# A change to a kernel

A Trainium2 kernel in raw Bass. Each change is traced through the code before it is run; then its result is given, and at the end why.

## The inputs

From the reference program:

~~~python
D_MODEL = 2048
BATCH = 1
SEQ = 512
DEPTH = 1
DEC_BATCH = 1
DEC_SEQ = 32
PAST_LEN = 512
CHUNK = 64
RMS_EPS = 1e-6
GDN_HEADS = 8
GDN_HEAD_DIM = 128
GDN_WIDTH = GDN_HEADS * GDN_HEAD_DIM
GDN_CONV = 4
GDN_CONV_DIM = 3 * GDN_WIDTH
DIFF_HEADS = 8
DIFF_HEAD_DIM = 64
DIFF_V_DIM = 2 * DIFF_HEAD_DIM
DIFF_QK_WIDTH = DIFF_HEADS * 2 * DIFF_HEAD_DIM
DIFF_WIDTH = DIFF_HEADS * DIFF_V_DIM
ATTN_BLOCK = 128
MEM_TOKENS = 256
MEM_HEADS = 4
MEM_HEAD_DIM = D_MODEL // MEM_HEADS
PEER_HEADS = 8
PEER_N_KEYS = 128
PEER_EXPERTS = PEER_N_KEYS * PEER_N_KEYS
PEER_TOPK = 16
PEER_QUERY_DIM = 256
PEER_HALF = PEER_QUERY_DIM // 2
PEER_BLOCK = 128
IN_SIZES = (GDN_CONV_DIM, GDN_WIDTH, GDN_HEADS, GDN_HEADS, DIFF_QK_WIDTH, DIFF_QK_WIDTH, DIFF_WIDTH, D_MODEL, D_MODEL)
IN_COLS = sum(IN_SIZES)
kernel_name = 'hybrid_stream_gdn_diffattn_peer_step'
~~~

The reference program's inputs, by name, type and shape:

~~~text
x_prompt: float32 [1, 512, 2048]
x_sample: float32 [1, 32, 2048]
cache_diff_k: float32 [1, 1, 512, 8, 128]
cache_diff_v: float32 [1, 1, 512, 8, 128]
state_gdn: float32 [1, 1, 8, 128, 128]
state_conv: float32 [1, 1, 3, 3072]
cache_mem_k: float32 [1, 1, 256, 4, 512]
cache_mem_v: float32 [1, 1, 256, 4, 512]
mem_prompt: float32 [1, 256, 2048]
norm_mix_g: float32 [1, 2048]
w_in: float32 [1, 2048, 11280]
gdn_conv_w: float32 [1, 4, 3072]
gdn_a_log: float32 [1, 8]
gdn_dt_bias: float32 [1, 8]
gdn_norm_g: float32 [1, 128]
diff_lambda_q1: float32 [1, 64]
diff_lambda_k1: float32 [1, 64]
diff_lambda_q2: float32 [1, 64]
diff_lambda_k2: float32 [1, 64]
diff_subln_g: float32 [1, 128]
w_branch_a: float32 [1, 1024, 2048]
w_branch_b: float32 [1, 1024, 2048]
w_out: float32 [1, 2048, 2048]
norm_cross_g: float32 [1, 2048]
norm_mem_g: float32 [1, 2048]
w_mq: float32 [1, 2048, 2048]
w_mk: float32 [1, 2048, 2048]
w_mv: float32 [1, 2048, 2048]
w_mo: float32 [1, 2048, 2048]
norm_ffn_g: float32 [1, 2048]
peer_w_q: float32 [1, 2048, 2048]
peer_sub_keys: float32 [1, 8, 2, 128, 128]
peer_u: float32 [1, 16384, 2048]
peer_v: float32 [1, 16384, 2048]
final_norm_g: float32 [2048]
~~~

## The kernel

This version passes the check below. Parts that the changes do not touch are left out, as marked.

~~~python
from contextlib import ExitStack
import numpy as np
import concourse.bass as bass
from concourse import mybir
F32 = mybir.dt.float32
F32R = mybir.dt.float32r
U32 = mybir.dt.uint32
ACT = mybir.ActivationFunctionType
ALU = mybir.AluOpType
AX = mybir.AxisListType
P = 128
D = 2048
KD = D // P
NP_, NS = 512, 32
NT = NP_ + NS
HN = NT // 2
MEM = 256
HEADS = 8
DH = 128
CH = 64
NCH = NP_ // CH
NPAD = NP_ + CH
LEVELS = 6
MH, MD = 4, 512
EPS = 1e-6
NKEY = 128
TOPK = 16
QT = 5
R = 4
TAIL = 128
ND = NT - TAIL
Q_AT = (0, 128, 256, ND, 384)
Q_TAIL = 3
GT = 32
NGT = ND // GT
QUAD = 4
LAM_INIT = 0.2
T_MV, T_MK, T_GDN, T_FILL = 0, 16, 32, 64
T_MERGE, T_OUT, T_MQ, T_MO, T_PQ = 120, 136, 152, 168, 184
N_STREAM = T_PQ
N_FILL, F_GATE = T_MERGE - T_FILL, 24
F_TILE, F_HALF, F_SLOTS = 2 * KD, KD, 4
GDN_FILL = {"c_qb": 8, "c_kv": 16, "d_gu": 4, "d_a": 26, "d_r": (8, 7, 7, 7, 7), "a_x": 4, "d_rr": 9,
            "a_vn": 5, "a_o": 4}
ATT_FILL = {"vt": 4, "a": (8, 11, 13, 16, 15), "aT": 2, "obs": 3}
GDN_UNITS, ATT_UNITS = 128, 80
# ... lines 47 to 50 left out
N_WEIGHTS = T_PQ + 16
E_ROWS, E_V, E_END = 32, 16 + 128, 16 + 128 + 128
N_BLOCKS = NKEY // 8
ROW_B, ROW_C = 16, 24
ROW_D = ROW_C + 4 * NGT
CONST = {}
# ... lines 57 to 61 left out
N_CONST = _n
SMALL = {}
# ... lines 64 to 69 left out
N_SMALL = _n
def program(nc, t):
    with ExitStack() as ctx:
        def sem(name):
            return ctx.enter_context(nc.semaphore(name))
        base = -(-nc.sbuf_base // 32) * 32
        ring = ctx.enter_context(nc.sbuf_tensor("ring", [P, R, D], F32))
        H = ctx.enter_context(nc.sbuf_tensor("H", [P, KD, NT], F32))
        BIG = 2 * KD * NT
        OAB_N = HEADS * NPAD + HEADS * NT
        arena = ctx.enter_context(nc.sbuf_tensor("arena", [P, BIG + OAB_N], F32))
        TMP_N = 7680
        tmp = ctx.enter_context(nc.sbuf_tensor("tmp", [P, TMP_N], F32))
        const = ctx.enter_context(nc.sbuf_tensor("const", [P, N_CONST], F32))
        small = ctx.enter_context(nc.sbuf_tensor("small", [P, N_SMALL], F32))
        lamb = ctx.enter_context(nc.sbuf_tensor("lamb", [P, 8], F32))
        psum = ctx.enter_context(nc.psum_tensor("psum", [P, 8, 512], F32))
        def view(buf, start, *shape):
            n = int(np.prod(shape))
            v = buf[:, start:start + n]
            if len(shape) == 2:
                v = v.rearrange("p (a b) -> p a b", a=shape[0])
            if len(shape) == 3:
                v = v.rearrange("p (a b c) -> p a b c", a=shape[0], b=shape[1])
            return v, start + n
        def cst(name, rows=P):
            o, w = CONST[name]
            return const[0:rows, o:o + w]
        def sml(name):
            o, w = SMALL[name]
            return small[:, o:o + w]
# ... lines 101 to 105 left out
        X, _ = view(arena, 0, KD, NT)
        M, _ = view(arena, KD * NT, KD, NT)
        QKV, qkv_end = view(arena, 0, 3 * HEADS, NPAD)
        OA, _ = view(arena, BIG, HEADS, NPAD)
        OB, _ = view(arena, BIG + HEADS * NPAD, HEADS, NT)
        OC, _ = view(arena, BIG, KD, NT)
# ... lines 112 to 126 left out
        NORMS = ["mem", "mix", "cross", "ffn", "final"]
        def norm_halves(name):
            return [(0, MEM)] if name == "mem" else [(0, HN), (HN, HN)]
        def norm_act(act, name, src, dst):
            m = NORMS.index(name)
            for c in range(4):
                nc.scalar.activation(dst[:, 4 * c:4 * c + 4, :], src[:, 4 * c:4 * c + 4, :],
                                     ACT.Square).then_inc(sq_ready, 1)
            act.wait_ge(ss_ready, m + 1)
            halves = norm_halves(name)
            nc.scalar.activation(root[:, 0:len(halves), 0:halves[0][1]],
                                 psum[:, 4:4 + len(halves), 0:halves[0][1]],
                                 ACT.Sqrt, bias=eps, scale=1.0 / D).then_inc(root_ready, 1)
        def norm_pe(pe, name, dst):
            m = NORMS.index(name)
            for c in range(4):
                pe.wait_ge(sq_ready, 4 * m + c + 1)
                for k in range(4 * c, 4 * c + 4):
                    for b, (o, w) in enumerate(norm_halves(name)):
                        mm = nc.tensor.matmul(psum[:, 4 + b, 0:w], ones, dst[:, k, o:o + w],
                                              start=(k == 0), stop=(k == KD - 1))
            mm.then_inc(ss_ready, 1)
        def norm_dve(dve, name, src, dst, gain, quarter=None):
            m = NORMS.index(name)
            dve.wait_ge(root_ready, m + 1)
# ... lines 152 to 164 left out
        def freed(tile):
            return tile - (N_FILL if tile >= T_MERGE else 0) - 2 - T_MK + 1
# ... lines 167 to 179 left out
        def done(off, i=None, per=None):
            off -= N_FILL if off >= T_MERGE else 0
            return off + 1 if i is None else i * per + (off + 1)
# ... lines 183 to 190 left out
        BG = arena[0:64, a_end:a_end + NPAD]
# ... lines 192 to 228 left out
        def hc(ap, w=CH):
            return ap.rearrange("p (h c) -> p h c", c=w)
        def bW(rows):
            return psum[0:rows, 6:8, :].rearrange("p b (h c) -> p (b h) c", c=DH)
# ... lines 233 to 272 left out
        def hregion(start, a, b):
            return view(H[:, :, :].rearrange("p a b -> p (a b)"), start, a, b)
# ... lines 275 to 289 left out
        AT_RING, AT_H, AT_X = 0, R * D, R * D + KD * NT
        AT_M = AT_X + KD * NT
        AT_OAB = AT_M + KD * NT
        AT_TMP = AT_OAB + OAB_N
        def placed(name, offset, shape, dt=F32R):
            v = nc.alloc_sbuf_tensor_at(name, [P] + list(shape), dt, offset=base + 4 * offset)
            return v[tuple(slice(None) for _ in range(1 + len(shape)))]
        def as_f32(ap):
            return ap.bitcast(F32)
        e_raw = [ring[:, b, :] for b in range(R)]
        e_lo = [placed(f"e_lo{b}", AT_RING + b * D, [D]) for b in range(R)]
        e_hi = [placed(f"e_hi{b}", AT_X + b * D, [D]) for b in range(2)]
# ... lines 302 to 316 left out
        last, e = view(arena, e, 1, NKEY)
        last = last[:, 0, :]
# ... lines 319 to 329 left out
        tiu = ctx.enter_context(nc.sbuf_tensor("tiu", [P, QT, 2 * TOPK], U32))
        selu = ctx.enter_context(nc.sbuf_tensor("selu", [P, 3, QT, TOPK], U32))
        eidx = ctx.enter_context(nc.sbuf_tensor("eidx", [P, P], U32))
        pk = {n: sem("peer_" + n) for n in
              "keys_in qs s sev top gexp sl slT slTe eq g gev gfree hTp hTe idx".split()}
        x_saved, x_back = sem("x_saved"), sem("x_back")
        hid, e = view(tmp, 0, 2, ND)
        slotT, e = view(tmp, e, 3, 4 * P)
        OH = []
# ... lines 339 to 344 left out
        CQ = QUAD * ND
        c_hi = [placed(f"c_hi{b}", AT_TMP + 2 * ND + 2 * b * CQ, [QUAD, ND]) for b in range(2)]
        c_lo = [placed(f"c_lo{b}", AT_TMP + 2 * ND + (2 * b + 1) * CQ, [QUAD, ND]) for b in range(2)]
        assert 2 * ND + 4 * CQ <= TMP_N
        hidv = [view(arena, BIG + 2 * b * CQ, QUAD, ND)[0] for b in range(2)]
        gatv = [view(arena, BIG + (2 * b + 1) * CQ, NGT, QUAD * GT)[0] for b in range(2)]
        assert 4 * CQ <= OAB_N
        pick_v = [view(arena, KD * NT + b * D, 1, D)[0][:, 0, :] for b in range(4)]
        Y = H[:, :, :]
        Z = M
        e_in = [sem(f"e_in{b}") for b in range(R)]
        e_rounded, e_split, e_end = sem("e_rounded"), sem("e_split"), sem("e_end")
        h_made, h_rounded, h_split = sem("h_made"), sem("h_rounded"), sem("h_split")
        q_free, hid_free, hid_ready = sem("q_free"), sem("hid_free"), sem("hid_ready")
# ... lines 359 to 361 left out
        hidv_in, gatv_in = [sem(f"hidv_in{b}") for b in range(2)], [sem(f"gatv_in{b}") for b in range(2)]
        c_ready, c_rounded, c_split = sem("c_ready"), sem("c_rounded"), sem("c_split")
        y_full, y_free, y_out = sem("y_full"), sem("y_free"), sem("y_out")
        def upto(count, reg=None, per=0):
            return count if reg is None else reg * per + count
        def tail_slots(r):
            if r < ROW_C:
                return range(0)
            if r < ROW_D:
                return range((r - ROW_C) * 3 // 2, (r - ROW_C + 1) * 3 // 2)
            done = 6 * NGT
            return range(min(TAIL, done + (r - ROW_D) * 6 // 5), min(TAIL, done + (r - ROW_D + 1) * 6 // 5))
        def tail_two(r):
            return [*tail_slots(r), *tail_slots(r + 1)]
        ROW_DOTS = max(r for r in range(NKEY) if len(tail_slots(r)))
        block = ctx.enter_context(nc.Block())
        @block.sync
        def _(sp):
# ... lines 380 to 386 left out
            def next_tile(i, k):
                return t["weights"][bass.ds(i * R + k, 1)].rearrange("o p n -> p (o n)")
            with sp.Fori(1, T_FILL // R + 1) as i:
                for k in range(R):
                    sp.wait_ge(tile_done, i * R + (k - R + 1))
                    sp.dma_start(ring[:, k, :], next_tile(i, k)).then_inc(w_full[k], 16)
            for tile in range(T_FILL + R, T_MERGE + R):
                sp.wait_ge(fill_full, 2 * (tile - R - T_FILL + 1))
                sp.dma_start(ring[:, tile % R, :], t["weights"][tile]).then_inc(w_full[tile % R], 16)
            with sp.Fori(T_MERGE // R + 1, N_STREAM // R) as i:
                for k in range(R):
                    sp.wait_ge(tile_done, i * R + (k - R + 1 - N_FILL))
                    sp.dma_start(ring[:, k, :], next_tile(i, k)).then_inc(w_full[k], 16)
            def load(n, src, reg=None, per=0):
                if reg is None and n < R:
                    sp.wait_ge(tile_done, N_STREAM - N_FILL - R + n + 1)
                else:
                    sp.wait_ge(e_end, upto(n - R + 1, reg, per))
                sp.dma_start(e_raw[n % R], src).then_inc(e_in[n % R], 16)
            def queries_and_rows(reg=None):
                for j in range(2):
                    query = t["weights"][T_PQ + j] if reg is None else \
                        t["weights"][bass.ds(reg * 2 + (T_PQ + j), 1)].rearrange("o p n -> p (o n)")
                    row = t["uT"][j] if reg is None else \
                        t["uT"][bass.ds(reg * 2 + j, 1)].rearrange("o p n -> p (o n)")
                    load(2 * j, query, reg, 4)
                    load(2 * j + 1, row, reg, 4)
            queries_and_rows()
            with sp.Fori(1, ROW_B // 2) as i:
                queries_and_rows(i)
            for r in range(ROW_B, NKEY - 8):
                load(r + 16, t["uT"][r])
            for b in range(2):
                sp.wait_ge(g_out[b], 16 * ((NGT + 1 - b) // 2))
            def load_quad(k):
                b = k % 2
                sp.wait_ge(hid_out[1], 16 * (QUAD // 2) * (k + 1))
                sp.wait_ge(hid_out[0], 16 * (QUAD // 2) * (k + 1))
                if k >= 2:
                    sp.wait_ge(c_split, k - 1)
                sp.dma_start(hidv[b], t["hid"][QUAD * k:QUAD * k + QUAD].rearrange("r p n -> p r n"))\
                    .then_inc(hidv_in[b], 16)
                sp.dma_start(gatv[b], t["gates"][:, :, QUAD * k:QUAD * k + QUAD, :].rearrange("t p r n -> p t (r n)"))\
                    .then_inc(gatv_in[b], 16)
            for k in range(2):
                load_quad(k)
            for r in range(NKEY - 8, NKEY):
                load(r + 16, t["uT"][r])
            for B in range(N_BLOCKS):
                for half in range(2):
                    for p in range(4):
                        m = 4 * B + p
                        cols = slice(half * D // 2, (half + 1) * D // 2)
                        n = E_V + 8 * B + 4 * half + p
                        sp.wait_ge(e_end, n - R + 1)
                        sp.dma_start(e_raw[n % R].rearrange("p (r n) -> p r n", r=2),
                                     t["v"][2 * m:2 * m + 2, :, cols].rearrange("r p n -> p r n"))\
                            .then_inc(e_in[n % R], 16)
                    if B < N_BLOCKS - 1:
                        load_quad(2 * B + 2 + half)
            sp.wait_ge(norm_ready, len(NORMS))
            sp.dma_start(t["y"], Z).then_inc(y_out, 16)
            sp.wait_ge(y_out, 16)
        @block.gpsimd
        def _(pool):
            nc.gpsimd.memset(xp[:, :, 0:3], 0.0).then_inc(zeroed, 1)
            for g in range(4):
                pool.wait_ge(staged, g + 1)
                pool.dma_start(t["mem_v"][:, :, g * 512:(g + 1) * 512], stage[g % 2]).then_inc(stage_out[g % 2], 16)
            for k in range(KD):
                pool.wait_ge(staged, 4 + k + 1)
                pool.dma_start(t["mem_k"][k], stage[k % 2][:, 0, 0:MEM]).then_inc(stage_out[k % 2], 16)
            pool.wait_ge(norm_ready, 2)
            nc.gpsimd.memset(QKV[:, :, NT:NPAD], 0.0)
            nc.gpsimd.memset(OA[:, :, NT:NPAD], 0.0)
            nc.gpsimd.memset(BG, 0.0)
            pool.drain().then_inc(zeroed, 1)
            pool.wait_ge(ba_done, 1)
            nc.gpsimd.memset(Sp, 0.0).then_inc(zeroed, 1)
            pool.wait_ge(conv_done, 3 * HEADS)
            pool.wait_ge(qk_done, HEADS)
            pool.dma_start(t["conv_state"], conv_out).then_inc(outs, 16)
            pool.wait_ge(s["d_s"], NCH)
            pool.dma_start(t["state_p"], Sp).then_inc(outs, 16)
            pool.wait_ge(outs, 32)
            pool.dma_start(Sp, t["state_in"]).then_inc(state_in, 16)
            pool.wait_ge(s["d_s"], NCH + 1)
            pool.dma_start(t["state_s"], Sp).then_inc(outs, 16)
            def rows_of(h):
                for j, src in enumerate((t["q_rows"], t["k_rows"], t["v_rows"])):
                    pool.dma_start(rows[h % 2][:, j, :], src[h]).then_inc(rows_in[h % 2], 16)
            def cache_of(h):
                pool.dma_start(kc, t["cache_k"][h]).then_inc(at["cache_in"], 16)
                pool.dma_start(vc, t["cache_v"][h]).then_inc(at["cache_in"], 16)
# ... lines 481 to 497 left out
            pool.dma_start(X, t["xT"]).then_inc(x_again, 16)
            with pool.Fori(0, KD // 2) as i:
                for b in range(2):
                    src = t["gate_in"][:, bass.ds(i * 2 + b, 1)].rearrange("g o p n -> p (g o) n")
                    pool.wait_ge(merged, i * 2 + (b + 1))
                    pool.dma_start(gate2[b], src).then_inc(gate_in[b], 16)
            for b in range(2):
                pool.wait_ge(stage_out[b], 16 * 10)
            with pool.Fori(0, MH) as h:
                srcs = [t["mem_k"][bass.ds(h * 4, 4)].rearrange("c p n -> p c n"),
                        t["cmem_k"][bass.ds(h * 4, 4)].rearrange("c p n -> p c n"),
                        t["mem_v"][:, :, bass.ds(h * MD, MD)],
                        t["cmem_v"][:, :, bass.ds(h * MD, MD)]]
                pool.wait_ge(ca["qfree"], h + 1)
                for dst, src in zip((mkp, mks, mvp, mvs), srcs):
                    pool.dma_start(dst, src).then_inc(ca_kv, 16)
            pool.wait_ge(x_done, 2)
            pool.dma_start(t["x_mid"], X).then_inc(x_saved, 16)
# ... lines 516 to 518 left out
            def save_hid(r, reg=None, per=0):
                dst = t["hid"][r] if reg is None else \
                    t["hid"][bass.ds(reg * per + r, 1)].rearrange("o p n -> p (o n)")
                pool.wait_ge(hid_ready, upto(r + 1, reg, per))
                pool.dma_start(dst, hid[:, r % 2, :]).then_inc(hid_out[r % 2], 16)
            with pool.Fori(0, ROW_C // 2) as i:
                for q in range(2):
                    save_hid(q, i, 2)
            pool.wait_ge(pk["idx"], 1)
            def take_u(k):
                if k >= 2:
                    pool.wait_ge(dotted, k - 1)
                pool.indirect_dma_start(pick_u[k % 2], None, t["u"], bass.IndirectOffsetOnAxis(eidx[:, k:k + 1], 0))\
                    .then_inc(u_picked[k % 2], 16)
            for r in range(ROW_C, NKEY):
                for k in tail_slots(r + 1) if r > ROW_C else tail_two(r):
                    take_u(k)
                save_hid(r)
                if r < ROW_D and r % 4 == 3:
                    g = (r - ROW_C) // 4
                    pool.wait_ge(pk["gev"], g + 1)
                    pool.dma_start(t["gates"][g], Gs[g % 2]).then_inc(g_out[g % 2], 16)
            pool.wait_ge(e_end, E_V)
            pool.dma_start(Y, t["x_mid"]).then_inc(x_back, 16)
            experts = t["v"].rearrange("r p n -> (r p) n")
            for k in range(TAIL):
# ... lines 545 to 549 left out
        def _(pe):
            pe.wait_ge(consts_in, 32)
            def wait_first(semaphore, value):
                pe.wait_ge(semaphore, value)
                pe.sem_inc(pe_turn, 1)
# ... lines 555 to 597 left out
            def fill(u, units):
                for u in range(u, u + units):
# ... lines 600 to 603 left out
                    if k == 0 and half >= 2:
                        pe.wait_ge(fill_free, half - 1)
                    b = half % 2
                    mm = nc.tensor.matmul(psum[:, b, 0:HN], ring[:, tile % R, k * P:(k + 1) * P],
# ... lines 608 to 611 left out
            def gdn_block(c, u):
# ... lines 613 to 680 left out
                pe.wait_ge(s["a_o"], one)
                nc.tensor.matmul(bG, ones, sqo, start=True, stop=True).then_inc(s["p_oss"], 1)
                return u
            pe.wait_ge(qk_done, HEADS)
# ... lines 685 to 807 left out
            pe.wait_ge(ca["oev"], 2 + 16)
            with pe.Fori(0, 4) as i:
                for k in range(4):
                    gemm_tile(pe, (i, 4, T_MO + k), OC)
            norm_pe(pe, "ffn", H)
            for k in range(KD):
                if k % 4 == 0:
                    pe.wait_ge(h_made, k // 4 + 1)
                mm = nc.tensor.transpose(psum[:, 4 + k // 4, (k % 4) * P:(k % 4 + 1) * P], H[:, k, ND:NT], ident)
                if k % 4 == 3:
                    mm.then_inc(pk["hTp"], 1)
            def split_products(n, c):
                w_hi, w_lo = e_hi[n % 2][:, c * P:(c + 1) * P], e_lo[n % R][:, c * P:(c + 1) * P]
                return (w_hi, h_hi), (w_hi, h_lo), (w_lo, h_hi)
            def query_tile(n, j, reg):
                pe.wait_ge(e_split, upto(n + 1, reg, 4))
                pe.wait_ge(q_free, upto(j + 1, reg, 2))
                for c in range(KD):
                    if reg is None and j == 0 and c % 4 == 0:
                        pe.wait_ge(h_split, c // 4 + 1)
                    for i, (w, h) in enumerate(split_products(n, c)):
                        for b in range(2):
                            mm = nc.tensor.matmul(psum[:, b, 0:HN], w, h[:, c, b * HN:(b + 1) * HN],
                                                  start=(c == 0 and i == 0), stop=(c == KD - 1 and i == 2))
                mm.then_inc(e_end, 1)
            def row_tile(n, r, reg=None, per=0, rows=0):
                pe.wait_ge(e_split, upto(n + 1, reg, per))
                pe.wait_ge(hid_free, upto(r + 1, reg, rows))
                for c in range(KD):
                    for i, (w, h) in enumerate(split_products(n, c)):
                        mm = nc.tensor.matmul(psum[:, 2 + r % 2, 0:ND], w, h[:, c, 0:ND],
                                              start=(c == 0 and i == 0), stop=(c == KD - 1 and i == 2))
                mm.then_inc(e_end, 1)
            def scores(j, reg):
                key = skT[:, j, :] if reg is None else skT[:, bass.ds(reg * 2 + j, 1), :].rearrange("p o n -> p (o n)")
                pe.wait_ge(pk["qs"], upto(j + 1, reg, 2))
                pe.wait_ge(pk["sev"], upto(j + 1, reg, 2))
                for q in range(QT):
                    rows = P if q < 4 else NS
                    out = psum[0:rows, 4 + 2 * j + q // 4, (q % 4) * P:(q % 4 + 1) * P]
                    mm = nc.tensor.matmul(out, qps[:, j, Q_AT[q]:Q_AT[q] + rows], key, start=True, stop=True)
                mm.then_inc(pk["s"], 1)
            def queries_and_rows(reg=None):
                for j in range(2):
                    query_tile(2 * j, j, reg)
                    row_tile(2 * j + 1, j, reg, 4, 2)
                    if reg is None and j == 0:
                        pe.wait_ge(pk["keys_in"], 16)
                        pe.wait_ge(pk["hTe"], 4)
                    scores(j, reg)
            queries_and_rows()
            with pe.Fori(1, ROW_B // 2) as i:
                queries_and_rows(i)
            for r in range(ROW_B, ROW_C):
                row_tile(r + 16, r)
                if r == ROW_C - 3:
                    pe.wait_ge(pk["sl"], 1)
                    for j in range(3):
                        for b, q in enumerate((0, 1, 2, 4)):
                            mm = nc.tensor.transpose(psum[:, 4 + j, b * P:(b + 1) * P], slots[:, j, q, :], ident)
                    mm.then_inc(pk["slT"], 1)
            def gate_step(step, reg=None):
                pe.wait_ge(pk["eq"], upto(step + 1, reg, 16))
                pe.wait_ge(pk["gfree"], upto(step + 1, reg, 16))
                for n in range(4):
                    mm = nc.tensor.matmul(psum[:, 4 + step % 4, n * P:(n + 1) * P], OH[step % 2][:, 1, n],
                                          OH[step % 2][:, 0, n], start=True, stop=True)
                mm.then_inc(pk["g"], 1)
            with pe.Fori(0, NGT // 2) as i:
                for q in range(8):
                    row_tile(ROW_C + q + 16, ROW_C + q, i, 8, 8)
                    for g in range(2):
                        gate_step(2 * q + g, i)
            for r in range(ROW_D - 4, ROW_D):
                row_tile(r + 16, r)
                for g in range(2):
                    gate_step(2 * (r - ROW_C) + g)
            with pe.Fori(0, (NKEY - ROW_D) // 4) as i:
                for q in range(4):
                    row_tile(ROW_D + q + 16, ROW_D + q, i, 4, 4)
            pe.wait_ge(pk["gfree"], 8 * NGT + 4)
            pe.wait_ge(hid_free, NKEY + 2)
            pe.sem_inc(y_free, 8)
            def pair_tile(half, p, reg):
                n = E_V + 4 * half + p
                quad = p // 2
                pe.wait_ge(e_split, upto(n + 1, reg, 8))
                if half == 0 and p % 2 == 0:
                    pe.wait_ge(c_split, upto(quad + 1, reg, 2))
                for d in range(8):
                    if p == 0:
                        pe.wait_ge(y_free, upto(8 * half + d + 1, reg, 16))
                    for r in range(2):
                        cols = slice((r * 8 + d) * P, (r * 8 + d + 1) * P)
                        w_hi, w_lo = e_hi[n % 2][:, cols], e_lo[n % R][:, cols]
                        for j, (w, c) in enumerate(((w_hi, c_hi), (w_hi, c_lo), (w_lo, c_hi))):
                            mm = nc.tensor.matmul(psum[:, d, 0:ND], w, c[quad][:, 2 * (p % 2) + r, :],
                                                  start=(p == 0 and r == 0 and j == 0),
                                                  stop=(p == 3 and r == 1 and j == 2))
                    if p == 3:
                        mm.then_inc(y_full, 1)
                if p == 3:
                    pe.drain().then_inc(e_end, 1)
                else:
                    mm.then_inc(e_end, 1)
            with pe.Fori(0, N_BLOCKS) as i:
                for half in range(2):
                    for p in range(4):
                        pair_tile(half, p, i)
            pe.wait_ge(tail_sum, TAIL)
            pe.wait_ge(y_free, 16 * N_BLOCKS + 4)
            for k in range(KD):
                mm = nc.tensor.transpose(psum[:, k // 4, (k % 4) * P:(k % 4 + 1) * P], ytok[:, k * P:(k + 1) * P],
                                         ident)
                if k % 4 == 3:
                    mm.then_inc(tail_T, 1)
            pe.wait_ge(y_free, 16 * N_BLOCKS + 8)
            norm_pe(pe, "final", Z)
        @block.scalar
        def _(act):
            act.wait_ge(consts_in, 32)
            act.wait_ge(mem_in, 16)
            norm_act(act, "mem", memT, hmT)
            for g in range(4):
                act.wait_ge(tile_done, T_MV + 4 * g + 4)
                if g >= 2:
                    act.wait_ge(stage_out[g % 2], 16)
                nc.scalar.activation(stage[g % 2], psum[:, 2 * (g % 2):2 * (g % 2) + 2, :], ACT.Copy)\
                    .then_inc(mv_free, 1)
                act.drain().then_inc(staged, 1)
            for n in range(KD):
                act.wait_ge(tile_done, T_MK + n + 1)
                act.wait_ge(stage_out[n % 2], 16 * (2 + n // 2))
                nc.scalar.activation(stage[n % 2][:, 0, 0:MEM], psum[:, 2 * (n % 2), 0:MEM], ACT.Copy)\
                    .then_inc(acc_free, 1)
                act.drain().then_inc(staged, 1)
            act.wait_ge(x_in, 16)
            norm_act(act, "mix", X, H)
            act.wait_ge(lam_parts, 1)
            nc.scalar.activation(lamb[:, 2:4], lamb[:, 0:2], ACT.Exp).then_inc(lam_exp, 1)
            act.wait_ge(ba_full, 1)
            act.wait_ge(zeroed, 2)
            ba = psum[:, 6:8, 0:HN]
            def halves(ap):
                return ap.rearrange("p (h n) -> p h n", n=HN)
            bgw = BG[:, 0:NT]
            dt, al = sml("dt_bias")[32:40, :], sml("a_log")[32:40, :]
            nc.scalar.activation(halves(bgw[0:8, :]), ba[0:8], ACT.Sigmoid)
            nc.scalar.activation(halves(bgt[32:40, 0:NT]), ba[32:40], ACT.Abs, bias=dt)
            nc.scalar.activation(halves(bgw[32:40, :]), ba[32:40], ACT.Relu, bias=dt).then_inc(ba_free, 1)
            act.drain()
            nc.scalar.activation(bgt[32:40, 0:NT], bgt[32:40, 0:NT], ACT.Exp, scale=-1.0)
            nc.scalar.activation(lamb[32:40, 6:7], al, ACT.Exp)
            act.drain()
            nc.scalar.activation(bgt[32:40, 0:NT], bgt[32:40, 0:NT], ACT.Ln, bias=1.0).then_inc(ba_parts, 1)
            state = sml("conv_state").rearrange("p (c n) -> p c n", n=3)
            act.wait_ge(zeroed, 1)
            with act.Fori(0, HEADS) as i:
                for j in range(3):
                    tail = state[:, bass.ds(i * 3 + j, 1), :].rearrange("p o n -> p (o n)")
# ... lines 968 to 976 left out
                    if j < 2:
# ... lines 978 to 980 left out
                        nc.scalar.activation(sqk[:, j, :], cq[:, j, :], ACT.Square).then_inc(qk_sq, 1)
                    else:
                        v = QKV[:, bass.ds(i + 2 * HEADS, 1), :].rearrange("p o n -> p (o n)")
                        nc.scalar.activation(v[:, 0:NP_], yc[:, j, 0:NP_], ACT.Silu)
# ... lines 985 to 992 left out
            def serve(u, units):
                for half in range(u // F_HALF, (u + units) // F_HALF):
                    n, b, slot = half // 2, half % 2, half % F_SLOTS
                    cols = slice(b * HN, (b + 1) * HN)
                    if n < F_GATE:
                        dst = t[("q_rows", "k_rows", "v_rows")[n % 3]][n // 3][:, cols]
                    else:
                        dst = t["gate_in"][(n - F_GATE) // KD, (n - F_GATE) % KD][:, cols]
                    act.wait_ge(fill_full, half + 1)
                    if half >= F_SLOTS:
                        act.wait_ge(fill_out[slot], 16 * (half // F_SLOTS))
                    nc.scalar.activation(fst[:, slot, :], psum[:, b, 0:HN], ACT.Copy,
                                         scale=0.125 if n < F_GATE and n % 3 == 0 else 1.0).then_inc(fill_free, 1)
                    act.wait_ge(fill_free, half + 1)
                    act.dma_start(dst, fst[:, slot, :]).then_inc(fill_out[slot], 16)
                return u + units
            def gdn_block(c, dyn, u):
# ... lines 1010 to 1089 left out
            with act.Fori(0, 4) as i:
                for k in range(4):
                    dst = M[:, bass.ds(i * 4 + k, 1), :].rearrange("p o (h n) -> p (o h) n", n=HN)
                    act.wait_ge(tile_done, done(T_MQ + k, i, 4))
                    nc.scalar.activation(dst, acc[k % 2], ACT.Copy, scale=MD ** -0.5).then_inc(acc_free, 1)
            act.drain()
            act.sem_inc(ca["oev"], 2)
# ... lines 1097 to 1123 left out
            def round_e(n, reg=None, per=0):
                act.wait_ge(e_in[n % R], upto(16 * (n // R + 1), reg, 16 * per // R))
                if reg is not None or n >= 2:
                    act.wait_ge(e_end, upto(n - 1, reg, per))
                nc.scalar.activation(e_hi[n % 2], e_raw[n % R], ACT.Copy).then_inc(e_rounded, 1)
            def query_out(n, j, reg=None):
                act.wait_ge(e_end, upto(n + 1, reg, 4))
                nc.scalar.activation(halves(qps[:, j, :]), psum[:, 0:2, 0:HN], ACT.Copy).then_inc(q_free, 1)
                act.drain().then_inc(pk["qs"], 1)
            def row_out(n, r, reg=None, per=0, rows=0):
                act.wait_ge(e_end, upto(n + 1, reg, per))
                if reg is not None or r >= 2:
                    act.wait_ge(hid_out[r % 2], upto(16 * (r // 2), reg, 8 * rows))
                nc.scalar.activation(hid[:, r % 2, :], psum[:, 2 + r % 2, 0:ND], ACT.Gelu_apprx_tanh)\
                    .then_inc(hid_free, 1)
                act.drain().then_inc(hid_ready, 1)
# ... lines 1140 to 1148 left out
            def queries_and_rows(reg=None):
                for j in range(2):
                    query_out(2 * j, j, reg)
                    round_e(2 * j + 2, reg, 4)
                    row_out(2 * j + 1, j, reg, 4, 2)
                    round_e(2 * j + 3, reg, 4)
# ... lines 1155 to 1169 left out
            def gate_out(step):
                g, k = step // 8, step % 8
                dst = Gs[g % 2][:, :, 4 * k:4 * k + 4].rearrange("p a n -> p n a")
                act.wait_ge(pk["g"], step + 1)
                if k == 0 and g >= 2:
                    act.wait_ge(g_out[g % 2], 16 * (g // 2))
                nc.scalar.activation(dst, psum[:, 4 + step % 4, :].rearrange("p (n a) -> p n a", n=4),
                                     ACT.Copy).then_inc(pk["gfree"], 1)
                if k == 7:
                    act.drain().then_inc(pk["gev"], 1)
            def round_c(k):
                act.wait_ge(c_ready, k + 1)
                if k >= 2:
                    act.wait_ge(e_end, E_V + 8 * (k // 2 - 1) + 4 + 2 * (k % 2) + 2)
                nc.scalar.activation(c_hi[k % 2], hidv[k % 2], ACT.Copy).then_inc(c_rounded, 1)
            for r in range(ROW_C, NKEY):
                row_out(r + 16, r)
# ... lines 1187 to 1207 left out
        def _(dve):
# ... lines 1209 to 1256 left out
            def over_heads(mask):
                return mask.unsqueeze(1).to_broadcast([CH, HEADS, CH])
# ... lines 1259 to 1368 left out
            with dve.Fori(0, 4) as i:
                for d in range(4):
# ... lines 1371 to 1379 left out
                    dve.drain().then_inc(merged, 1)
            def residual(first):
                with dve.Fori(0, 4) as i:
                    for k in range(4):
                        dst = X[:, bass.ds(i * 4 + k, 1), :].rearrange("p o (h n) -> p (o h) n", n=HN)
                        dve.wait_ge(tile_done, done(first + k, i, 4))
                        nc.vector.tensor_tensor(dst, dst, acc[k % 2], ALU.add).then_inc(acc_free, 1)
                dve.drain().then_inc(x_done, 1)
            dve.wait_ge(x_again, 16)
            residual(T_OUT)
            norm_dve(dve, "cross", X, H, sml("g_cross"))
            with dve.Fori(0, MH) as h:
                dve.wait_ge(ca["s"], h * 2 + 1)
                nc.vector.tensor_reduce(mst[:, 0:4], psum[:, 4:6, :].rearrange("p b (q n) -> p (b q) n", n=MEM),
                                        AX.X, ALU.max, negate=True).then_inc(ca["m"], 1)
                dve.wait_ge(ca["s"], h * 2 + 2)
                nc.vector.tensor_reduce(mst[0:NS, 4:5], psum[0:NS, 6, 0:MEM], AX.X, ALU.max, negate=True)\
# ... lines 1397 to 1409 left out
            NEG = -3.0e38
# ... lines 1411 to 1416 left out
            def split_e(n, reg=None, per=0):
                dve.wait_ge(e_rounded, upto(n + 1, reg, per))
                nc.vector.tensor_tensor(e_lo[n % R], e_raw[n % R], as_f32(e_hi[n % 2]), ALU.subtract)\
                    .then_inc(e_split, 1)
            split_e(0)
            nc.vector.memset(tv[:, 4, :], 0.0)
# ... lines 1423 to 1427 left out
            def tiles(buf, lo, hi):
                return [buf[0:P if q < 4 else NS, q, lo:hi] for q in range(QT)]
# ... lines 1430 to 1454 left out
            def candidates(i):
# ... lines 1456 to 1469 left out
                dve.drain()
            def best_of(cols):
                for q in range(QT):
                    nc.vector.max(bestv[:, q, 8:16], cwork[:, q, :])
# ... lines 1474 to 1483 left out
                dve.drain()
            def keys_of(a, cols):
                four = [P, QT, TOPK, TOPK]
                eq4 = eqb.rearrange("p (q k) j -> p q k j", q=QT)
                nc.vector.tensor_tensor(eq4, abf[:, a].unsqueeze(3).to_broadcast(four),
                                        iota[:, 0:TOPK].unsqueeze(1).unsqueeze(1).to_broadcast(four),
                                        ALU.is_equal)
                dve.drain()
                nc.vector.tensor_tensor(eq4, eq4, tif4[:, :, a, :].unsqueeze(2).to_broadcast(four), ALU.mult)
                dve.drain()
                nc.vector.tensor_reduce(slots[:, a, :, cols], eq4, AX.X, ALU.add)
                dve.drain()
            top_keys(0, 0)
            split_e(3)
            split_e(4)
            with dve.Fori(0, HEADS - 1) as i:
                cols = bass.ds(i * TOPK, TOPK)
                top_keys(i, 1)
                split_e(5, i, 4)
                candidates(i)
                split_e(6, i, 4)
                best_of(cols)
                top_keys(i, 2)
                split_e(7, i, 4)
                keys_of(0, cols)
                split_e(8, i, 4)
                keys_of(1, cols)
            cols = slice((HEADS - 1) * TOPK, HEADS * TOPK)
            top_keys(HEADS - 1, 1)
            split_e(33)
            candidates(HEADS - 1)
            split_e(34)
            best_of(cols)
            split_e(35)
            for a in range(2):
                keys_of(a, cols)
            dve.sem_inc(pk["top"], 1)
            split_e(36)
# ... lines 1522 to 1540 left out
            def one_hots(step):
                oh = OH[step % 2]
                if step >= 2:
                    dve.wait_ge(pk["g"], step - 1)
                for n in range(4):
                    tok = 4 * step + n
                    nc.vector.tensor_scalar(oh[:, 0, n], iota, slotT[:, 0, tok:tok + 1], slotT[:, 2, tok:tok + 1],
                                            ALU.is_equal, ALU.mult)
                    nc.vector.tensor_scalar(oh[:, 1, n], iota, slotT[:, 1, tok:tok + 1], None, ALU.is_equal)
                dve.drain().then_inc(pk["eq"], 1)
            def tail_dot(k):
                dve.wait_ge(u_picked[k % 2], 16 * (k // 2 + 1))
                nc.vector.scalar_tensor_tensor(out=pick_u[k % 2], in0=pick_u[k % 2], scalar=1.0, in1=Htok,
                                               op0=ALU.mult, op1=ALU.mult, accum_out=hid_t[:, k:k + 1])\
                    .then_inc(dotted, 1)
            def coefficients(k):
                b = k % 2
                for sem_in in (hidv_in, gatv_in):
                    dve.wait_ge(sem_in[b], 16 * (k // 2 + 1))
                c = hidv[b].rearrange("p r (t n) -> p t r n", t=NGT)
                nc.vector.tensor_tensor(c, c, gatv[b].rearrange("p t (r n) -> p t r n", r=QUAD), ALU.mult)\
                    .then_inc(c_ready, 1)
            def split_c(k):
                dve.wait_ge(c_rounded, k + 1)
                nc.vector.tensor_tensor(c_lo[k % 2], hidv[k % 2], as_f32(c_hi[k % 2]), ALU.subtract)\
                    .then_inc(c_split, 1)
            for r in range(ROW_C, NKEY):
                if r < ROW_D:
                    for g in range(2):
                        one_hots(2 * (r - ROW_C) + g)
                split_e(r + 17)
                if r >= NKEY - 3 and r < NKEY - 1:
                    split_c(r - (NKEY - 3))
                for k in tail_slots(r):
                    tail_dot(k)
                if r == ROW_DOTS:
                    dve.wait_ge(hid_act, 1)
                    nc.vector.tensor_tensor(coef_t, hid_t, gate_t, ALU.mult)
                    dve.drain()
                    for k in range(2):
                        coefficients(k)
            def tail_add(k):
                dve.wait_ge(v_picked[k % 4], 16 * (k // 4 + 1))
                if k == 0:
                    add = nc.vector.tensor_scalar(ytok, pick_v[0], coef_t[:, 0:1], None, ALU.mult)
                else:
                    add = nc.vector.scalar_tensor_tensor(out=ytok, in0=pick_v[k % 4], scalar=coef_t[:, k:k + 1],
                                                         in1=ytok, op0=ALU.mult, op1=ALU.add)
                dve.drain().then_inc(tail_sum, 1)
            def sums(B, half):
                for d in range(8):
                    dst = Y[:, 8 * half + d, 0:ND]
                    dve.wait_ge(y_full, 16 * B + 8 * half + d + 1)
                    nc.vector.tensor_tensor(dst, dst, psum[:, d, 0:ND], ALU.add).then_inc(y_free, 1)
            for B in range(N_BLOCKS):
                more = B < N_BLOCKS - 1
                for half in range(2):
                    for p in range(4):
                        m = 8 * B + 4 * half + p
                        if E_V + m + 1 < E_END:
                            split_e(E_V + m + 1)
                        if B and m % 8 == 0:
                            split_c(2 * B + 1)
                        if more and m % 8 == 7:
                            split_c(2 * B + 2)
                        if p == 3:
                            if m == 3:
                                dve.wait_ge(x_back, 16)
                            sums(B, half)
                        tail_add(m)
                        if more and (m % 8 == 3 or m % 8 == 4):
                            coefficients(2 * B + 2 + (m % 8) // 4)
            for c in range(4):
                dst = Y[:, 4 * c:4 * c + 4, ND:NT]
                dve.wait_ge(tail_T, c + 1)
                nc.vector.tensor_tensor(dst, dst, psum[:, c, :].rearrange("p (k n) -> p k n", k=4), ALU.add)
            dve.drain().then_inc(x_done, 1)
            norm_dve(dve, "final", Y, Z, sml("g_final"))
INPUTS = [("consts", (P, N_CONST)), ("small", (P, N_SMALL)), ("xT", (P, KD, NT)), ("memT", (P, KD, MEM)),
          ("w_ba", (P, KD, 64)), ("weights", (N_WEIGHTS, P, D)), ("uT", (NKEY, P, D)), ("u", (NKEY * P, D)),
          ("v", (NKEY, P, D)),
          ("sub_keys", (P, 2 * HEADS, NKEY)), ("state_in", (P, HEADS, DH)), ("ndist", (P, 4, NP_)),
          ("ndist_s", (NS, NT)), ("cache_k", (HEADS, P, NP_)), ("cache_v", (HEADS, P, 4, DH)),
          ("cmem_k", (KD, P, MEM)), ("cmem_v", (P, 2, D))]
OUTPUTS = [("y", (P, KD, NT)), ("k_rows", (HEADS, P, NT)), ("v_rows", (HEADS, P, NT)),
           ("mem_k", (KD, P, MEM)), ("mem_v", (P, 2, D)), ("state_p", (P, HEADS, DH)),
           ("state_s", (P, HEADS, DH)), ("conv_state", (P, HEADS, 18))]
def constants():
    c = np.zeros((P, N_CONST), np.float32)
    def put(name, a):
        o, w = CONST[name]
        a = np.asarray(a, np.float32)
        c[:a.shape[0], o:o + w] = a
    i, j = np.arange(CH)[:, None], np.arange(CH)[None, :]
    put("ident", np.eye(P))
    put("ones", np.ones((P, P)))
    put("upper", i <= j)
    put("ge", i <= j)
    put("strict", i > j)
    put("nstrict", -1.0 * (i > j))
    put("levels", np.concatenate([(i // (2 << l) == j // (2 << l)) & (i // (1 << l) % 2 == 1)
                                  & (j // (1 << l) % 2 == 0) for l in range(LEVELS)], 1))
    put("iota", np.tile(np.arange(P), (P, 1)))
    put("eps", np.full((P, 2), EPS))
    put("slopes", np.tile(2.0 ** (-8.0 * (np.arange(HEADS) + 1) / HEADS), (P, 1)))
    q, k = np.arange(NP_)[:, None], np.arange(NP_)[None, :]
    dist = np.where(k // CH <= q // CH, -np.abs(q - k), -1e30).astype(np.float32)
    qs, ks = NP_ + np.arange(NS)[:, None], np.arange(NT)[None, :]
    dist_s = np.where(ks // CH <= qs // CH, -np.abs(qs - ks), -1e30).astype(np.float32)
    return c, np.ascontiguousarray(dist.reshape(4, P, NP_).transpose(1, 0, 2)), dist_s
def tiles(w):
    K, N = w.shape
    return w.reshape(K // P, P, N // P, P).transpose(2, 1, 0, 3).reshape(N // P, P, -1)
def chunked(w):
    return w.T.reshape(w.shape[1] // P, P, w.shape[0]).transpose(1, 0, 2)
def lay_out(i):
# ... lines 1657 to 1666 left out
    stream[T_GDN + 3:T_FILL:4] = z_t
    for j, w in enumerate((dq_t, dk_t, dv_t)):
        stream[T_FILL + j:T_FILL + F_GATE:3] = w
    stream[T_FILL + F_GATE:T_FILL + F_GATE + KD] = ga_t
# ... lines 1671 to 1678 left out
    small = np.zeros((P, N_SMALL), np.float32)
    def put(name, v, rows=slice(0, P)):
        o, w = SMALL[name]
        small[rows, o:o + w] = v
# ... lines 1683 to 1687 left out
    put("g_diff", i["diff_subln_g"][0][:, None])
    put("dt_bias", i["gdn_dt_bias"][0][:, None], slice(32, 40))
    put("a_log", i["gdn_a_log"][0][:, None], slice(32, 40))
    put("lambdas", np.concatenate([i["diff_lambda_" + n][0] for n in ("q1", "k1", "q2", "k2")])[None, :])
    put("conv_w", i["gdn_conv_w"][0].reshape(4, 3, HEADS, P).transpose(3, 2, 1, 0).reshape(P, -1))
# ... lines 1693 to 1706 left out
def kernel(**inputs):
# ... lines 1708 to 1713 left out
    for name, shape in INPUTS:
# ... lines 1715 to 1717 left out
        t[name] = nc.dram_tensor("in_" + name, a.shape, F32, kind="ExternalInput").ap()
    for name, shape in OUTPUTS:
        t[name] = nc.dram_tensor("out_" + name, shape, F32, kind="ExternalOutput").ap()
    for name, shape in (("gates", (NGT, P, NKEY, GT)), ("hid", (NKEY, P, ND)), ("x_mid", (P, KD, NT)),
                        ("q_rows", (HEADS, P, NT)), ("gate_in", (2, KD, P, NT))):
        t[name] = nc.dram_tensor(name, shape, F32, kind="Internal").ap()
# ... lines 1724 to 1737 left out
~~~

## The check

Each version is built for the chip and then run in the instruction-level simulator with its race detector on. The run must end, and the outputs must be finite and agree with the reference within bounds. A version can fail by a data race, a semaphore race, a deadlock, NaN or inf, wrong values, a read of memory that it has not written, or a refusal by the build. The simulator fills memory that was never written with NaN and refuses most reads of bytes that still belong to an earlier tile. The race detector takes semaphore waits and drains, with what follows from them, as order. Queue order serves between TensorE's matmuls and transposes, except in the row-tile case below; on another engine it does not order a compute instruction's write after an earlier compute instruction's read, whatever the distance. It also counts as data races, when nothing orders them, two engines on one PSUM bank and 32-partition quadrant, reads included; two matmuls from different row tiles of one tiling mode into one bank and quadrant; and two Pool instructions in which different Q7 cores both read or both write the same 16 partitions, the cores being counted from each operand's start partition. A wait on an engine's compute instruction covers its earlier compute instructions. Most reads of SBUF or PSUM bytes last written under another tensor's name are refused, padding included.

## Change 1, to the kernel above

~~~diff
--- before.py
+++ after.py
@@ -436,7 +436,8 @@
                 for half in range(2):
                     for p in range(4):
                         m = 4 * B + p
-                        cols = slice(half * D // 2, (half + 1) * D // 2)
+                        side = half if B % 2 == 0 else 1 - half
+                        cols = slice(side * D // 2, (side + 1) * D // 2)
                         n = E_V + 8 * B + 4 * half + p
                         sp.wait_ge(e_end, n - R + 1)
                         sp.dma_start(e_raw[n % R].rearrange("p (r n) -> p r n", r=2),
@@ -888,40 +889,46 @@
             pe.wait_ge(pk["gfree"], 8 * NGT + 4)
             pe.wait_ge(hid_free, NKEY + 2)
             pe.sem_inc(y_free, 8)
-            def pair_tile(half, p, reg):
-                n = E_V + 4 * half + p
-                quad = p // 2
-                pe.wait_ge(e_split, upto(n + 1, reg, 8))
-                if half == 0 and p % 2 == 0:
-                    pe.wait_ge(c_split, upto(quad + 1, reg, 2))
-                for d in range(8):
-                    if p == 0:
-                        pe.wait_ge(y_free, upto(8 * half + d + 1, reg, 16))
-                    for r in range(2):
-                        cols = slice((r * 8 + d) * P, (r * 8 + d + 1) * P)
-                        w_hi, w_lo = e_hi[n % 2][:, cols], e_lo[n % R][:, cols]
-                        for j, (w, c) in enumerate(((w_hi, c_hi), (w_hi, c_lo), (w_lo, c_hi))):
-                            mm = nc.tensor.matmul(psum[:, d, 0:ND], w, c[quad][:, 2 * (p % 2) + r, :],
-                                                  start=(p == 0 and r == 0 and j == 0),
-                                                  stop=(p == 3 and r == 1 and j == 2))
-                    if p == 3:
-                        mm.then_inc(y_full, 1)
-                if p == 3:
-                    pe.drain().then_inc(e_end, 1)
-                else:
-                    mm.then_inc(e_end, 1)
-            with pe.Fori(0, N_BLOCKS) as i:
-                for half in range(2):
-                    for p in range(4):
-                        pair_tile(half, p, i)
+            def pair_tiles(m0, begins, ends, seg, reg=None):
+                for p in range(4):
+                    n = E_V + m0 + p
+                    first, last = begins and p == 0, ends and p == 3
+                    pe.wait_ge(e_split, upto(n + 1, reg, 16))
+                    if m0 % 8 == 0 and p % 2 == 0:
+                        pe.wait_ge(c_split, upto(m0 // 4 + p // 2 + 1, reg, 4))
+                    for d in range(8):
+                        if first:
+                            pe.wait_ge(y_free, upto(8 * seg + d + 1, reg, 16))
+                        for r in range(2):
+                            cols = slice((r * 8 + d) * P, (r * 8 + d + 1) * P)
+                            w_hi, w_lo = e_hi[n % 2][:, cols], e_lo[n % R][:, cols]
+                            for j, (w, c) in enumerate(((w_hi, c_hi), (w_hi, c_lo), (w_lo, c_hi))):
+                                mm = nc.tensor.matmul(psum[:, d, 0:ND], w, c[p // 2][:, 2 * (p % 2) + r, :],
+                                                      start=(first and r == 0 and j == 0),
+                                                      stop=(last and r == 1 and j == 2))
+                        if last:
+                            mm.then_inc(y_full, 1)
+                    if last:
+                        pe.drain().then_inc(e_end, 1)
+                    else:
+                        mm.then_inc(e_end, 1)
+            pair_tiles(0, True, True, 0)
+            with pe.Fori(0, N_BLOCKS // 2 - 1) as i:
+                pair_tiles(4, True, False, 1, i)
+                pair_tiles(8, False, True, 1, i)
+                pair_tiles(12, True, False, 2, i)
+                pair_tiles(16, False, True, 2, i)
+            pair_tiles(8 * N_BLOCKS - 12, True, False, N_BLOCKS - 1)
+            pair_tiles(8 * N_BLOCKS - 8, False, True, N_BLOCKS - 1)
+            pair_tiles(8 * N_BLOCKS - 4, True, True, N_BLOCKS)
             pe.wait_ge(tail_sum, TAIL)
-            pe.wait_ge(y_free, 16 * N_BLOCKS + 4)
+            pe.wait_ge(y_free, 8 * N_BLOCKS + 12)
             for k in range(KD):
                 mm = nc.tensor.transpose(psum[:, k // 4, (k % 4) * P:(k % 4 + 1) * P], ytok[:, k * P:(k + 1) * P],
                                          ident)
                 if k % 4 == 3:
                     mm.then_inc(tail_T, 1)
-            pe.wait_ge(y_free, 16 * N_BLOCKS + 8)
+            pe.wait_ge(y_free, 8 * N_BLOCKS + 16)
             norm_pe(pe, "final", Z)
         @block.scalar
         def _(act):
@@ -1587,10 +1594,10 @@
                     add = nc.vector.scalar_tensor_tensor(out=ytok, in0=pick_v[k % 4], scalar=coef_t[:, k:k + 1],
                                                          in1=ytok, op0=ALU.mult, op1=ALU.add)
                 dve.drain().then_inc(tail_sum, 1)
-            def sums(B, half):
+            def sums(seg):
                 for d in range(8):
-                    dst = Y[:, 8 * half + d, 0:ND]
-                    dve.wait_ge(y_full, 16 * B + 8 * half + d + 1)
+                    dst = Y[:, 8 * (seg % 2) + d, 0:ND]
+                    dve.wait_ge(y_full, 8 * seg + d + 1)
                     nc.vector.tensor_tensor(dst, dst, psum[:, d, 0:ND], ALU.add).then_inc(y_free, 1)
             for B in range(N_BLOCKS):
                 more = B < N_BLOCKS - 1
@@ -1603,10 +1610,10 @@
                             split_c(2 * B + 1)
                         if more and m % 8 == 7:
                             split_c(2 * B + 2)
-                        if p == 3:
-                            if m == 3:
-                                dve.wait_ge(x_back, 16)
-                            sums(B, half)
+                        if m == 3:
+                            dve.wait_ge(x_back, 16)
+                        if m % 8 == 3 or m == 8 * N_BLOCKS - 1:
+                            sums((m + 5) // 8)
                         tail_add(m)
                         if more and (m % 8 == 3 or m % 8 == 4):
                             coefficients(2 * B + 2 + (m % 8) // 4)
~~~

### Trace

1. The hunks in order.
 - SP v loads: a new name `side` picks the 1024-column half of `t["v"]`, flipping on odd blocks. The ring slot, the `e_end` wait and `e_in` are unaltered.
 - PE: `pair_tile` becomes `pair_tiles(m0, begins, ends, seg, reg)`. It touches PSUM banks 0 to 7, `e_hi`/`e_lo`, `c_hi`/`c_lo`, and the waits on `e_split`, `c_split` and `y_free`. It increments `y_full` and `e_end`. A first call, a loop of 7 trips and three closing calls replace the loop of 16.
 - PE tail: the `y_free` waits become `8 * N_BLOCKS + 12` and `+ 16`.
 - DVE `sums(seg)`: the destination is `8 * (seg % 2) + d` and the wait is `8 * seg + d + 1`.
 - DVE caller: `sums` is called at `m % 8 == 3` and at the last m, with argument `(m + 5) // 8`. The `x_back` wait stays at m = 3.

2. Does the load side give each segment one column half? N_BLOCKS is 128 // 8 = 16.
 - Block 0: half 0 gives side 0, half 1 gives side 1.
 - Block 1: half 0 gives side 1, half 1 gives side 0.
 - Block 2: half 0 gives side 0.
 So tiles 0 to 3 are side 0, tiles 4 to 11 side 1, tiles 12 to 19 side 0. Block 15 half 1 (tiles 124 to 127) is side 0. That makes 17 segments, segment s being on side s % 2, and segment 16 on side 0. Rows still come from `t["v"][2 * m:2 * m + 2, :, cols]` with SP's own m = 4B + p, and the slice is still 1024 wide. The plan holds together here.

3. Do the PE calls cover every tile once?
 - `pair_tiles(0, True, True, 0)` takes tiles 0 to 3.
 - Trip 0 of the loop takes 4 to 19, trip 3 takes 52 to 67, trip 6 takes 100 to 115.
 - The closing calls have m0 = 116, 120 and 124.
 All 128 are covered. `upto(n + 1, reg, 16)` gives E_V + 16i + m0 + p + 1, the count reached once that tile is split. Each trip adds 16, a multiple of R = 4, so `n % 2` and `n % R` name the same slots as the runtime tile.

4. Are the coefficient waits right? For m0 = 8, `m0 // 4 + p // 2 + 1` gives 3 and 4, for quads 2 and 3 of block 1. For m0 = 16 it gives 5 and 6, and each trip adds 4, which is two blocks of two quads. For m0 = 120 it gives 31 and 32, the last two quads. Second halves (m0 % 8 == 4) reuse quads already waited for. `round_c(k)` waits for `e_end` at E_V + 8(k//2 − 1) + 4 + 2(k%2) + 2, and the order of tiles is unaltered, so this still marks the last use of quad k − 2.

5. Accumulation flags: could a second start wipe a partial sum? A segment of 8 tiles starts only with `first and r == 0 and j == 0`, once per bank d, and the second call has begins False. The Trainium skill's PSUM page says a first matmul clears the bits of its bank and written quadrants, and later ones add where the bit is set. Each bank holds one group here, and the printed ACT and DVE code of this phase writes none of these banks. The sums come out as meant.

6. Does PE ask the right `y_free`? `pe.sem_inc(y_free, 8)` puts it at 8.
 - Segment 0 asks 1 to 8 and passes.
 - Segment 1 (m0 = 4, seg 1, i = 0) asks 9 to 16: bank 0 needs one increment from the sum of segment 0.
 - Segment 2 asks 17 to 24; segment 15 asks 121 to 128; segment 16 asks 129 to 136.
 With 17 sums of 8 the final value is 8 + 136 = 144, matching `8 * N_BLOCKS + 16`; 140 means banks 0 to 3 of the last sum. PE's counts are consistent, provided DVE sums segment s when it ends.

7. What does `y_full` reach? After segment 0, at tile 3, PE has made 8 increments, one per d. Segment 1 raises it to 16 only at tile 11, the `ends` call. `sums(seg)` waits for 8·seg + d + 1, so `sums(0)` would ask 1 to 8 and `sums(1)` asks 9 to 16.

8. Which seg does the DVE caller pass? DVE has `m = 8 * B + 4 * half + p`. Segment s ends at m = 8s + 3.
 - m = 3: (3 + 5) // 8 = 1, where segment 0 has ended.
 - m = 11: 16 // 8 = 2, where segment 1 has ended.
 - m = 123: 128 // 8 = 16, where segment 15 has ended.
 - m = 127: 132 // 8 = 16, which is right.
 So the arguments run 1 to 16 and then 16 again. No call makes `sums(0)`. Every call but the last is one too high.

9. Consequence at m = 3, followed on both queues. DVE has issued `split_e(E_V + 4)`, passes `dve.wait_ge(x_back, 16)`, and enters `sums(1)`. With d = 0 it waits for `y_full` at 9. PE has finished tiles 0 to 3, so `y_full` is 8. PE enters `pair_tiles(4, True, False, 1, i)`: the `e_split` wait for 149 is met by the split of tile 148, m0 % 8 is 4 so there is no `c_split` wait, and then with d = 0 it waits for `y_free` at 9. `y_free` is 8.

10. Can anything else move either count? `y_full` is incremented only by PE's `mm.then_inc(y_full, 1)` under `last`. `y_free` is incremented by the initial 8 and by the add in `sums`. If left-out lines added more, the old totals would not fit: 8 + 256 = 264 is exactly the old final wait `16 * N_BLOCKS + 8`. DVE waits for PE's ninth `y_full`, and PE waits for DVE's first add. Each engine is stopped at its own wait, so neither gets past.

11. Is the `x_back` wait itself able to be met? Pool's load of `Y` follows `pool.wait_ge(e_end, E_V)`, reached before the v phase, so it is no obstacle. Had DVE run on, it would also have added banks to the wrong half of Y (segment 0's sums into columns 8 to 15), but the run never gets that far.

12. Is there an earlier fault? Up to tile 3 the PE operands, banks and waits equal the old ones: `first` at p = 0, `last` at p = 3, and the drain before `e_end`. The new operands are the same tiles with the same shapes, and `side` is a Python integer. Nothing points to a refusal or race before the stop.

13. Weighing: the off-by-one in `sums((m + 5) // 8)` stops DVE and PE against each other on every schedule, at the first sum. The misplaced sums come only behind it. The forecast is a deadlock.

Verdict before the run: it deadlocks (chance of passing: 2 in 100).

### Result

The version deadlocked.

~~~text
DeadlockException: Deadlock detected!
simulate(): machine quiescent with 27 timeline(s) still parked — deadlock:
  core 0 I-11088: parked on SemWait { wait: SyncWait { sync_type: semaphore, id: 254, ant_name: Some("y_free"), wait_mode: sem_ge_reg, wait_value: None, wait_reg: Some("PE_tmp_11085") }, receive_overhead_ns: 29 }
  core 0 I-15351: parked on SemWait { wait: SyncWait { sync_type: semaphore, id: 225, ant_name: Some("e_end"), wait_mode: sem_ge_imm, wait_value: Some(149), wait_reg: None }, receive_overhead_ns: 8 }
  core 0 I-18983: parked on SemWait { wait: SyncWait { sync_type: semaphore, id: 253, ant_name: Some("y_full"), wait_mode: sem_ge_imm, wait_value: Some(9), wait_reg: None }, receive_overhead_ns: 7 }
[cut]
~~~

## Trying a fix

Step 8 found it. The parked waits are PE's on `y_free`, DVE's on `y_full` at 9, with PE having made 8, and one on `e_end` at 149, which tile 4 would supply. `(m + 4) // 8` gives 0, 1, ..., 15 and finally 16.

~~~diff
--- before.py
+++ after.py
@@ -1614,5 +1614,5 @@
                             dve.wait_ge(x_back, 16)
                         if m % 8 == 3 or m == 8 * N_BLOCKS - 1:
-                            sums((m + 5) // 8)
+                            sums((m + 4) // 8)
                         tail_add(m)
                         if more and (m % 8 == 3 or m % 8 == 4):
~~~

At m = 3, 11, ..., 123 the argument becomes 0 to 15, and at 127 it is 16, so each `y_full` wait asks for a segment whose splits DVE has already issued, and each sum reaches its own half of Y. `y_free` ends at 144. Quad reuse still follows `e_end`. The remaining risk is a left-out line that rests on the old sum after every half, or a drain count. Chance of passing: 91 in 100.

The patched version passed the check.

The run confirms that the corrected index ends the deadlock and that the outputs agree in the simulator; the patched version was not run on a chip. The patch cures the fault: it adds no wait and gives up no part of the change, and the longer segments and flipped column halves stay. The index is computed at this one place only. The risk that the forecast left to left-out lines did not show.

## Why change 1 failed

The rule comes from the code: a wait needs an increment that can still come, so a sum may ask only for a segment that PE can close without that sum and without anything that DVE issues after it, later splits included. Before the change, `sums(B, half)` ran at p = 3 of each half and asked only for the sums that PE closes at that same tile. A chip would hang as well (not run); the Trainium skill's hang page lists unsatisfiable waits as a cause.

The trace in hindsight. The forecast was right. Step 8 decided it by running the index at m = 3, 11, 123 and 127; step 9 carried the first value to the two waits at 9. One line of step 8 is loose: "Segment s ends at m = 8s + 3" does not hold for segment 16, which ends at m = 127, as the step's own list then treats it. The wrong Y half named in step 11 was never reached, and the patched version does not have it, since `seg % 2` then follows the segment that has ended. Its passing run also bears out steps 2 to 6 for the simulator: load sides, tile cover, flags and the `y_free` totals stand there unaltered.

To carry over. When accumulation segments are merged or shifted against a consumer loop, compute the index the consumer passes at the first, a middle and the last call, and compare the count it awaits with what the producer can signal without that call and what the consumer issues after it.
